# A change to a kernel

A Trainium2 kernel in raw Bass. Each change is traced through the code before it is run; then its result is given, and at the end why.

## The inputs

From the reference program:

~~~python
D_MODEL = 1024
BATCH = 1
SEQ = 256
DEPTH = 2
EPS = 1e-6
GRID_W = 64
D_MIX = D_MODEL
HEAD_DIM = 64
ATT_HEADS = (D_MIX // 2) // HEAD_DIM
ATT_KV_HEADS = 2
ATT_GROUP = ATT_HEADS // ATT_KV_HEADS
ATT_WIDTH = ATT_HEADS * HEAD_DIM
KV_WIDTH = ATT_KV_HEADS * HEAD_DIM
ATT_SCALE = HEAD_DIM ** -0.5
Q_BLOCK = 128
ROPE_THETA = 10000.0
ROPE_AXIS_DIM = HEAD_DIM // 2
HGRN_WIDTH = D_MIX // 4
HGRN_DK = 64
HGRN_DV = 64
HGRN_HEADS = HGRN_WIDTH // HGRN_DV
HGRN_CHUNK = 16
CONV_WIDTH = D_MIX - ATT_WIDTH - HGRN_WIDTH
CONV_KERNEL = 31
CONV_PAD = (CONV_KERNEL - 1) // 2
D_FF = 4 * D_MODEL
IN_COLS = ATT_WIDTH + 2 * KV_WIDTH + 5 * HGRN_WIDTH + 2 * CONV_WIDTH
N_A_LAYERS = DEPTH // 2
N_B_LAYERS = DEPTH - N_A_LAYERS
DN_ALPHA = (2.0 * DEPTH) ** 0.25
DN_BETA = (8.0 * DEPTH) ** -0.25
LN_EPS = 1e-5
HEAD_NORM_EPS = 1e-6
MIX_WIDTH = D_MODEL
MEM_LEN = 256
MEM_HEADS = 4
MEM_HEAD_DIM = D_MODEL // 16
MEM_WIDTH = MEM_HEADS * MEM_HEAD_DIM
GLA_HEADS = 4
GLA_GATE_RANK = 16
def setup_inputs(seed=0):
    out = dict(first_inputs(seed))
    for name, value in second_inputs(seed + 1).items():
        if name != "x":
            out[name + "_2"] = value
    return out
def setup_inputs(seed=0):
    import zlib
    import numpy as np
    out = dict(_drawn_inputs(seed))
    spreads = {}
    factors = {'q_norm': 5.952,
     'k_norm': 6.797,
     'conv_ln_b': 4.442,
     'a_b_gate_2': 8.0,
     'a_norm_g_2': 21.918}
    for name, (base, spread) in spreads.items():
        noise = np.random.default_rng([zlib.crc32(name.encode()), seed]).standard_normal(out[name].shape)
        drawn = base * np.exp(spread * noise) if base else spread * noise
        out[name] = jnp.asarray(drawn.astype(out[name].dtype))
    for name, factor in factors.items():
        out[name] = (out[name] * factor).astype(out[name].dtype)
    return out
~~~

## The kernel

This version passes the check below. Parts that the changes do not touch are left out, as marked.

~~~python
from contextlib import ExitStack
import numpy as np
import concourse.bass as bass
from concourse import mybir
F32 = mybir.dt.float32
BF16 = mybir.dt.bfloat16
F32R = mybir.dt.float32r
I32 = mybir.dt.int32
U32 = mybir.dt.uint32
ALU = mybir.AluOpType
# ... lines 11 to 16 stand in the diff
KT = D // P
DEPTH = 2
HP = 2048
SLOTS = 4
HEAD = 64
EPS = 1e-6
LN_EPS = 1e-5
HEADS = 4
LEVELS = 7
STEPS = LEVELS + 2
DIAGS = 12
TAPS_AT = [4, 4, 5, 4, 4, 4, 3, 3]
CONV_K = 31
CONV_PAD = 15
D_FF = 4096
GLA_H, GLA_K, GLA_V, GLA_C = 4, 96, 192, 64
MEM_H = 4
SLOT_H = 6
GROUPS = 3
DN_ALPHA = (2.0 * DEPTH) ** 0.25
NEG = -1.0e30
KEYS = 128
PH = 8
TOPK = 16
FULL, NARROW = 4, 4
CANDS = FULL * TOPK + (TOPK - FULL) * NARROW
PAIRS = KEYS // 2
AHEAD = 32
UNIT = 4
UNITS = TOK // UNIT
TABLE_AT = 12
TABLE_END = 24
GROUPS_IN = 2 * KT * (TABLE_END - TABLE_AT)
HOT = 2
STORE = 32
STORES = TOK // STORE
UPS = STORE // UNIT
GB = 8
GSTEPS = GB // 2
GLOADS = KEYS // GB
POOL_LO = 6
N_MEM = 2 * DEPTH
N_IN, N_OUT, N_UP, N_DOWN = 10, 4, 16, 16
N_FIRST = [N_IN + N_OUT + 1 + N_UP + N_DOWN + (1 if l == 0 else 0) for l in range(DEPTH)]
N_MIX2, N_WQ, N_DENSE, N_SHARED = [11, 10], 8, 2 * PAIRS, 6
N_OUT2 = [N_OUT + 1, N_OUT]
N_SECOND = [N_MIX2[l] + N_OUT2[l] + N_WQ + N_DENSE for l in range(DEPTH)]
HP_FIRST = [0, N_FIRST[0]]
HP_SHARED = sum(N_FIRST) + N_SECOND[0]
HP_SECOND = [sum(N_FIRST), HP_SHARED + N_SHARED]
HP_DENSE = [HP_SECOND[l] + N_MIX2[l] + N_OUT2[l] + N_WQ for l in range(DEPTH)]
HP_MEM = [HP_FIRST[0] + N_IN + N_OUT, HP_FIRST[1] - 1, HP_FIRST[1] + N_IN + N_OUT, HP_SECOND[0] + N_MIX2[0] + N_OUT]
N_HP = HP_SECOND[1] + N_SECOND[1]
def u_at(s):
    return s if s < AHEAD else 2 * s - AHEAD + 1
def units_at(s, q0, q1):
    g = 2 * KT * (s - TABLE_AT)
    return range(UNITS * (g + q0) // GROUPS_IN, UNITS * (g + q1) // GROUPS_IN) if TABLE_AT <= s < TABLE_END else range(0)
def v_at(s):
    return AHEAD + 2 * s if s < PAIRS - AHEAD else PAIRS + s
CONST = {}
_c = 0
for _n, _w in (("ident", 128), ("iota", 128), ("zero", 128), ("blk", 128), ("ones", 128), ("rot", 128),
               ("cos", 256), ("sin", 256), ("gscan", 64)):
    CONST[_n] = (_c, _c + _w)
    _c += _w
N_CONST = _c
PAR = {}
_c = 0
for _n, _w in (("norm_mix", 8), ("norm_mlp", 8), ("qg", 1), ("kg", 1), ("ng", 2), ("cw", 62), ("cb", 2),
               ("lng", 2), ("lnb", 2)):
    PAR[_n] = (_c, _c + _w)
    _c += _w
N_PAR = _c
class Steps:
    def __init__(self, eng, own):
        self.eng, self.own, self.count = eng, own, {}
    def mark(self, ins, s=None, n=1):
        s = self.own if s is None else s
        self.count[s.name] = self.count.get(s.name, 0) + n
        ins.then_inc(s, n)
        return self.count[s.name]
    def step(self, ins, s=None):
        s = self.own if s is None else s
        self.eng.wait_ge(s, self.mark(ins, s))
def build(nc, stream, x_in, mem_in, const_in, par_in, lb_in, par2_in, wg2_in, mask_in, lev_in, rows_in, sk_in, out):
    ctx = ExitStack()
    with ctx:
        sems = {}
        def sem(name):
            if name not in sems:
                sems[name] = ctx.enter_context(nc.semaphore(name))
            return sems[name]
        cursor = [(nc.sbuf_base + 63) // 64 * 64]
        end = nc.sbuf_usable_end // 64 * 64
        def at(name, shape, dt=F32, off=None):
            size = int(np.prod(shape[1:])) * (2 if dt == BF16 else 4)
            o = cursor[0] if off is None else off
            if off is None:
                cursor[0] += (size + 63) // 64 * 64
            assert o + size <= end, (name, o + size, end)
# ... lines 118 to 126 stand in the diff
        X = at("x", [P, TT, D])
        mix0 = cursor[0]
        LBS = at("lbs", [P, 16], off=end - 64)
        PR = at("pr", [P, DEPTH, N_PAR], off=end - 64 - 704)
        LB = at("lb", [P, DEPTH, 2, 2, 2], off=end - 64 - 704 - 64)
        top = end - 64 - 704 - 64
        E = at("e", [P, 2, 2 * TOK])
        F = at("f", [P, 2, 2 * TOK])
        MIXF = at("mixf", [P, KT, TOK], off=mix0)
        KS = at("ks", [P, 2, 2 * TOK])
        QS = at("qs", [P, 2, 2 * TOK])
        Q = at("q", [P, 2 * TOK])
        VR = at("vr", [P, TT, 256])
        GT = at("gt", [P, 2 * TOK])
        AC = at("ac", [P, 2 * TOK])
        EG = at("eg", [P, 2 * TOK])
        UP = at("up", [P, 2, TOK + 2 * CONV_PAD])
        W = at("w", [P, 2 * TOK])
        XX = at("xx", [P, 2, 2 * TOK])
        TB = at("tb", [P, 2 * TOK])
        ACC = at("acc", [P, 2 * TOK])
        SCN = at("scn", [P, 2 * TOK])
        TOT = [at("tot0", [P, 2, TOK]), at("tot1", [P, 2, TOK // 2])]
        SS = at("ss", [P, 2, 2, 512])
        DG = at("dg", [P, DIAGS, P])
        QK = at("qk", [P, 5, TOK])
        VA = at("va", [P, TT, P])
        r1 = cursor[0]
        QK2 = at("qk2", [P, 5, TOK])
        QK3 = at("qk3", [P, 5, TOK])
        LEV = at("lev", [P, LEVELS, 2, 64], off=top - 4 * LEVELS * 128)
        assert cursor[0] <= top - 4 * LEVELS * 128, (cursor[0], top)
        XS = at("xs", [P, TT, D], off=r1)
        PM = at("pm", [P, 3, 2, TOK], off=r1)
# ... lines 161 to 174 stand in the diff
        def par(l, name, i=0, n=1):
            c = PAR[name][0] + i
            return PR[:, l, c:c + n]
        def flat(t):
            return t.rearrange("p a b -> p (a b)")
        def halves(t, m):
            return t.rearrange("p (b s m) -> p b s m", s=2, m=m)
        cursor[0] = mix0
        ROWS = at("rows", [P, 2, D])
        MIX2 = at("mix2", [P, KT, TOK])
        KVL = at("kvl", [P, 1024])
        QM = at("qm", [P, 2, TOK])
        PM2 = at("pm2", [P, 2, 2, TOK])
        PT2 = at("pt2", [P, 2, 2, TOK])
        both = cursor[0]
        GO2 = at("go2", [P, TT, 768], off=both)
        GSQ = at("gsq", [P, GLA_V], off=both + 6144)
        GQ = at("gq", [P, 4, TOK])
        GK = at("gk", [P, 4, TOK])
        GV = at("gv", [P, TT, 768])
        GR = at("gr", [P, TT, 768])
        LG = at("lg", [P, 4, TOK])
        KTD = at("ktd", [P, 4, TOK], off=cursor[0] - 4096)
        GO = at("go", [P, TT, 768], off=cursor[0] - 4096)
        RG = at("rg", [P, TT, 768], off=cursor[0] + 2048)
        B = at("b", [P, 4, TOK])
        KE = at("ke", [P, 4, TOK])
        SM = at("sm", [P, 4, TOK], off=cursor[0] - 4096)
        QTD = at("qtd", [P, 4, TOK])
        QA = at("qa", [P, 4, 2 * GLA_C], off=both + 24576)
        QB = at("qb", [P, 4, GLA_C], off=both + 24576 + 2048)
        AT0 = at("at0", [P, 4, TOK])
        AT1 = at("at1", [P, 4, P])
        GM = at("gm", [P, P])
        WG2 = at("wg2", [P, 4 * GLA_K])
        P2 = at("p2", [P, 16])
        BL = at("bl", [P, 16])
        assert cursor[0] <= end
        EXA = at("exa", [P, 4, TOK], off=both - 8192)
        EXB = at("exb", [P, 4, TOK], off=both - 4096)
        cursor[0] = both
        QD = at("qd", [P, GROUPS * SLOT_H, TOK])
        KD = at("kd", [P, SLOT_H, TOK])
        VD = at("vd", [P, TT, 768])
        DM = at("dm", [P, TT, GROUPS * TOK])
        S3 = at("s3", [P, 2, GROUPS * TOK])
        PD = at("pd", [P, 2, 2, TOK])
        PTD = at("ptd", [P, 2, TOK])
        assert cursor[0] <= end
        x0 = mix0 - 8192
        slot = 2048
        topk0 = x0 + TABLE_AT * slot
        cursor[0] = topk0
        TFX = at("tfx", [P, 2, TT * PH, TOPK, TOPK], BF16, off=topk0)
        QP = at("qp", [P, 2 * PH, TOK])
        CD2 = at("cd2", [P, PH, CANDS], off=cursor[0])
        EQ = at("eq", [P, TT * PH, TOPK, TOPK], BF16, off=cursor[0] + 8192)
        SC = at("sc", [P, TT, 2 * PH, KEYS])
        S2 = at("s2", [P, TT, 2 * PH, KEYS], off=cursor[0])
        cd0 = cursor[0]
        CD = at("cd", [P, TT, PH, CANDS])
        BK = at("bk", [P, 4, TT * PH * TOPK], U32)
        BF = at("bf", [P, 4, TT * PH * TOPK])
        WIDE = at("wide", [P, TT * PH * TOPK])
        assert cursor[0] <= cd0 + 16384
        cursor[0] = cd0 + 16384
        TS = at("ts", [P, TT, 2 * PH, TOPK])
        TI = at("ti", [P, TT, 2 * PH, TOPK], U32)
        TF = at("tf", [P, TT, 2 * PH, TOPK])
        BS = at("bs", [P, TT * PH, TOPK])
        GX = at("gx", [P, TT * PH, TOPK])
        BJ = at("bj", [P, TT, PH, TOPK], U32)
        JF = at("jf", [P, 2, TT * PH, TOPK], BF16)
        GSUM = at("gsum", [P, TT * PH])
        SEL = at("sel", [P, 3, TT, PH * TOPK])
        SK = at("sk", [P, 2, KEYS])
        assert cursor[0] <= end
        free0 = cst0 + 4 * CONST["blk"][0]
        IOT = at("iot", [P, TOPK, TOPK], BF16, off=free0)
        PB = at("pb", [P, 2, TOK], off=free0 + 512)
        PF = at("pf", [P, TOK], off=free0 + 512 + 2048)
        assert free0 + 512 + 3072 <= cst0 + 4 * CONST["gscan"][0]
        NPF = at("npf", [P, UNITS], off=cst0 + 4 * CONST["gscan"][0])
        H = at("h", [P, AHEAD, 512], off=x0)
        STG = at("stg", [P, 2, KEYS, STORE], off=x0 + TABLE_END * slot)
# ... lines 260 to 265 stand in the diff
        cursor[0] = hot0
        OB = [at(f"ob{i}", [P, UNIT, KEYS]) for i in range(HOT)]
        OA = [at(f"oa{i}", [P, UNIT, KEYS]) for i in range(HOT)]
        assert cursor[0] <= end
        tab = [nc.dram_tensor(f"gate_table{l}", [STORES, KEYS, KEYS * STORE], F32).ap() for l in range(DEPTH)]
        x_scr = nc.dram_tensor("x_scratch", [P, TT, D], F32).ap()
        PS = [ctx.enter_context(nc.psum_tensor(f"lin{i}", [P, 512], F32)) for i in range(4)]
        M = [ctx.enter_context(nc.psum_tensor(f"m{i}", [P, 512], F32)) for i in range(4)]
        SB, TB2, OB2 = [M[0], M[1], PS[0]], [PS[2], PS[3]], [M[2], M[3]]
        mem_scr = nc.dram_tensor("mem_kv_scratch", [DEPTH, P, 1024], F32).ap()
        memt_scr = nc.dram_tensor("mem_turned_scratch", [2, P, KT * TOK], F32R).ap()
        raw_loaded = [sem(f"raw_loaded{i}") for i in range(SLOTS)]
        bank_free = [sem(f"bank_free{i}") for i in range(4)]
        hi_ready, lo_ready, hp_used = sem("hi_ready"), sem("lo_ready"), sem("hp_used")
        read_out = [True] * N_HP
        for l in range(DEPTH):
            for i in range(N_DOWN - 4):
                read_out[HP_FIRST[l] + N_IN + N_OUT + 1 + N_UP + i] = False
            for i in range(N_DENSE):
                read_out[HP_DENSE[l] + i] = False
        def reads_before(i):
            return sum(read_out[j] for j in range(i % 4, i, 4))
        def evicted(eng, i, it=0):
            eng.wait_ge(bank_free[i % 4], reads_before(i) + 1 + it)
        def tap_product(i):
            return (EG, AC)[i % 4 // 2][:, 256 * (i % 2):256 * (i % 2) + 256]
        block = ctx.enter_context(nc.Block())
        @block.sync
        def _(sp):
            sp.dma_start(X[:], x_in.rearrange("(t p) d -> p t d", p=P)).then_inc(sem("x_loaded"), 16)
            for i in range(SLOTS):
                if i == 1:
                    sp.wait_ge(sem("x_loaded"), 16)
                sp.dma_start(RAW[:, i, :], stream[i]).then_inc(raw_loaded[i], 16)
            rounds = N_HP // SLOTS
            with sp.Fori(1, rounds) as g:
                for i in range(SLOTS):
                    sp.wait_ge(lo_ready, g * SLOTS + (i + 1 - SLOTS))
                    sp.dma_start(RAW[:, i, :], stream[g * SLOTS + i]).then_inc(raw_loaded[i], 16)
            for i in range(SLOTS * rounds, N_HP):
                sp.wait_ge(lo_ready, i + 1 - SLOTS)
                sp.dma_start(RAW[:, i % SLOTS, :], stream[i]).then_inc(raw_loaded[i % SLOTS], 16)
            sp.wait_ge(sem("x_final"), 1)
            sp.dma_start(out.rearrange("(t p) d -> p t d", p=P), X[:]).then_inc(sem("out_stored"), 16)
            sp.wait_ge(sem("out_stored"), 16)
        def eight_heads_act(act, a, l, extra, between):
            def exps(n):
                g = 8 * l + n
                c = 16 + 8 * (n % 4)
                act.wait_ge(sem("nb_ready"), g + 1)
                if n >= 3:
                    act.wait_ge(sem("pt_done"), g - 2)
                for qt in range(2):
                    ins = act.activation(PM[:, n % 3, qt, :], SB[n % 3][:, 256 * qt:256 * qt + 256], ACT.Exp, scale=HEAD ** -0.5,
                                         bias=SMALL[:, c + 2 + qt:c + 3 + qt], accum_out=SMALL[:, c + 4 + qt:c + 5 + qt])
                a.mark(ins, sem("exp_ready"))
            def out_(n):
                act.wait_ge(sem("pv_done"), 8 * l + n + 1)
                o = 64 * (n // 4)
                a.mark(act.activation(MIXF[o:o + 64, n % 4, :], OB2[n % 2][o:o + 64, 0:256], ACT.Copy), sem("o_ready"))
            exps(0)
            exps(1)
            for n in range(8):
                g = 8 * l + n
                act.wait_ge(sem("pt_done"), g + 1)
                if n >= 2:
                    act.wait_ge(sem("pv_done"), g - 1)
                a.mark(act.activation(flat(PT[:, n % 2, :, :]), TB2[n % 2][:], ACT.Copy), sem("pt_ready"))
                if n + 2 < 8:
                    exps(n + 2)
                extra(n)
                if n >= 1:
                    out_(n - 1)
                between(n)
            out_(7)
            act.wait_ge(sem("o_ready"), 8 * l + 8)
        def attention_act(act, a, g0, heads, scale, dst, part, PM=PM, PT=PT, between=lambda n: None, panel=lambda n: None):
            def tail(n):
                g = g0 + n
                act.wait_ge(sem("pt_done"), g + 1)
# ... lines 346 to 368 left out
        def _(act):
# ... lines 370 to 395 left out
            def rms_rows(junk):
                for tt in range(TT):
                    a.step(act.activation(junk[:, tt, :], X[:, tt, :], ACT.Square, accum_out=SMALL[:, tt:tt + 1]))
                rstd(SMALL[:, 2:4], SMALL[:, 0:2], D, EPS, sem("row_rstd"))
# ... lines 400 to 405 left out
            def mem_evict(g):
                i = HP_MEM[g]
                act.wait_ge(hp_used, i + 1)
                act.activation(KVM[g][:], PS[i % 4][:], ACT.Copy).then_inc(bank_free[i % 4], 1)
                evicted(act, i)
                act.dma_start(mem_scr[g // 2][:, 512 * (g % 2):512 * (g % 2) + 512], KVM[g][:]).then_inc(sem("kvm_stored"), 16)
            act.wait_ge(sem("x_loaded"), 16)
            for l in range(DEPTH):
# ... lines 414 to 503 left out
                if l == 0:
                    for kp in range(4):
                        act.wait_ge(sem("mt_done"), kp + 1)
                        a.mark(act.activation(flat(MEMH[:, 2 * kp:2 * kp + 2, :]), M[kp][:], ACT.Copy), sem("memh_ready"))
# ... lines 508 to 511 left out
                rms_rows(XS2)
# ... lines 513 to 516 left out
                with act.Fori(0, N_UP // 4) as it:
                    for u in range(4):
                        hi(h1 + u + 3, it)
                        act.wait_ge(hp_used, h1 + u + 1 + it * 4)
                        act.wait_ge(sem("hid_ready"), 16 * l + u + 1 + it * 4)
                        act.activation(RB[:, u % 2, :], PS[(h1 + u) % 4][:], ACT.Relu).then_inc(bank_free[(h1 + u) % 4], 1)
                        evicted(act, h1 + u, it)
                        act.activation(flat(HH[:, bass.ds(it * 8 + 2 * u, 2), :]), RB[:, u % 2, :],
# ... lines 525 to 527 left out
            for l in range(DEPTH):
# ... lines 529 to 736 left out
                act.wait_ge(sem("kvm_stored"), 16 * N_MEM)
                for s in range(AHEAD):
                    turns = units_at(s, 0, 2 * KT)
# ... lines 740 to 830 left out
        def _(dve):
# ... lines 832 to 881 left out
            dve.memset(UP[:], 0.0).then_inc(sem("hid_ready"), 2)
            for l in range(DEPTH):
# ... lines 884 to 905 left out
                def step(st):
# ... lines 907 to 911 left out
                    for j in range(2):
# ... lines 913 to 916 left out
                        elif st <= LEVELS:
# ... lines 918 to 922 left out
                    if not 1 <= st <= LEVELS:
# ... lines 924 to 926 left out
                    for d in range(2):
                        tot = F[:, d, :] if n == 0 else TOT[(n - 1) % 2][:, d, 0:2 * TOK >> n]
                        tot = tot.rearrange("p (b s) -> p b s", s=2)
                        dve.wait_ge(sem("qs_ready"), 2 * ((LEVELS + 1) * l + n) + d + 1)
                        if st < LEVELS:
# ... lines 932 to 1010 left out
                if l == 0:
                    for kp in range(4):
                        dve.wait_ge(sem("memh_ready"), kp + 1)
                        m = slice(2 * kp, 2 * kp + 2)
                        v.mark(dve.tensor_tensor(flat(MEML[:, m, :]), M[kp][:], flat(MEMH[:, m, :].bitcast(F32)), ALU.subtract), sem("meml_ready"))
                residual(h0 + N_IN)
                h1 = h0 + N_IN + N_OUT + 1
                norm_rows(XS2, 2 * l + 2)
                xl_evict(1 + 2 * l, lambda k: par(l, "norm_mlp", k))
                lo_to(h1 + 3)
                with dve.Fori(0, N_UP // 4) as it:
                    for u in range(4):
                        lo(h1 + u + 3, it)
                        dve.wait_ge(bank_free[(h1 + u) % 4], reads_before(h1 + u) + 1 + it)
                        dve.tensor_tensor(SQ[:], RB[:, u % 2, :], RB[:, u % 2, :], ALU.mult).then_inc(sem("hsq2"), 1)
# ... lines 1026 to 1028 left out
                        dve.tensor_tensor(flat(HL[:, at_, :]), SQ[:], flat(HH[:, at_, :].bitcast(F32)), ALU.subtract)\
                           .then_inc(sem("hid_ready"), 1)
                        dve.wait_ge(sem("hid_ready"), 16 * l + u + 3 + it * 4)
                        if u == 3:
                            dve.wait_ge(sem("kvm_stored"), 16 * (2 * l + 1))
                            dve.wait_ge(sem("memt_stored"), 32)
# ... lines 1035 to 1067 left out
            for l in range(DEPTH):
# ... lines 1069 to 1305 left out
                for s in range(TABLE_AT, TABLE_END):
                    turns = units_at(s, 0, 2 * KT)
# ... lines 1308 to 1343 left out
        def _(pool):
# ... lines 1345 to 1359 left out
            turned = [t[:].rearrange("p k t -> p (k t)") for t in (MEMH, MEML)]
            add_products(0)
            pool.wait_ge(sem("memh_ready"), 4)
            pool.dma_start(memt_scr[0], turned[0]).then_inc(sem("memt_stored"), 16)
            pool.wait_ge(sem("meml_ready"), 4)
            pool.dma_start(memt_scr[1], turned[1]).then_inc(sem("memt_stored"), 16)
            pool.wait_ge(sem("memt_stored"), 32)
            for g in range(1, N_MEM):
# ... lines 1368 to 1391 left out
        def _(pe):
# ... lines 1393 to 1412 left out
            def half(i, modes, it=0, hh=XH, hl=XL, k0=0, first=True, last=True, between=lambda c: None, inst=None):
# ... lines 1414 to 1418 left out
                wh, wl = (t[s][:].rearrange("p (k n) -> p k n", k=KT) for t in (HI, LO))
                if modes == "rr":
                    for tt in range(TT):
                        if tt == 1:
                            between(0)
                        for k in range(KT):
                            operand(tt == 0, k)
                            ins = three(b[:, 256 * tt:256 * tt + 256], hh[:, k0 + k, P * tt:P * tt + P], hl[:, k0 + k, P * tt:P * tt + P],
                                        wh[:, k, :], wl[:, k, :], first and k == 0 and (last or tt == 0), last and k == KT - 1, skip_group_check=not (first and last))
                else:
                    for c, mode in enumerate(modes):
# ... lines 1430 to 1432 left out
                        if mode == "c":
                            for k in range(KT):
                                operand(c == 0, k)
                                ins = three(b[:, 256 * c:256 * c + 256], wh[:, k, n], wl[:, k, n], hh[:, k, :], hl[:, k, :], k == 0, k == KT - 1)
                        else:
                            for tt in range(TT):
                                for k in range(KT):
                                    ins = three(b[:, 256 * c + P * tt:256 * c + P * tt + P], hh[:, k, P * tt:P * tt + P], hl[:, k, P * tt:P * tt + P],
                                                wh[:, k, n], wl[:, k, n], k == 0, k == KT - 1)
                ins.then_inc(hp_used, 1)
                between(1)
            def wide(i, i0, n, hh, hl, k0, first, last, low={}):
                pe.wait_ge(lo_ready, i + 1)
                wh, wl = (t[i % SLOTS][:].rearrange("p (k n) -> p k n", k=KT // 2) for t in (HI, LO))
                for tt in range(TT):
# ... lines 1448 to 1450 left out
                    for k in (2, 3, 0, 1):
                        if k in low and tt == 0:
                            pe.wait_ge(sem("mix_low1"), low[k])
                        ins = three(PS[j % 4][:], hh[:, k0 + k, P * tt:P * tt + P], hl[:, k0 + k, P * tt:P * tt + P], wh[:, k, :], wl[:, k, :],
# ... lines 1455 to 1487 left out
            def mem_panel(g):
                pe.wait_ge(*((sem("meml_ready"), 4) if g == 0 else (sem("memt_loaded"), 32 * g)))
                half(HP_MEM[g], "rr" if g % 2 else "cc", hh=MEMH, hl=MEML)
            for l in range(DEPTH):
# ... lines 1492 to 1495 left out
                def products(st):
                    if st == 0:
                        pe.wait_ge(sem("ksum_ready"), l + 1)
                    else:
                        pe.wait_ge(sem("qs_ready"), 2 * ((LEVELS + 1) * l + st))
                        pe.wait_ge(sem("hsm_ready"), 2 * (STEPS * l + st))
                    last = [None, None]
                    for d in range(2):
                        for ht in range(2):
                            for tt in range(TT):
                                for j in range(2):
                                    o, c = slice(64 * j, 64 * j + 64), 256 * ht
                                    to = M[j][:, 256 * d + P * ht:256 * d + P * ht + P]
                                    if 1 <= st <= LEVELS:
# ... lines 1510 to 1518 left out
                def values(st):
                    pe.wait_ge(sem("hsm_ready"), 2 * (STEPS * l + st + 1))
                    last = [None, None]
                    for d in range(2):
                        for ht in range(2):
                            for tt in range(TT):
                                for j in range(2):
                                    o, c, h = slice(64 * j, 64 * j + 64), 256 * ht, 2 * ht + j
                                    sc = SS[:, st % 2, j, 256 * d + P * ht:256 * d + P * ht + P]
                                    if 1 <= st <= LEVELS:
# ... lines 1529 to 1532 left out
                                    elif tt == 0:
                                        query = c + P * (d if st == 0 else 1 - d)
                                        last[j] = pe.matmul(M[3][o, query:query + P], VR[:, d, 64 * h:64 * h + 64], sc, start=(st == 0 and d == 0 and ht == 0),
                                                            stop=(st > LEVELS), skip_group_check=True)
# ... lines 1537 to 1648 left out
                transposes(1 + 2 * l, XS2, lambda: pe.wait_ge(sem("rows_ready"), 2 * l + 2), 2)
# ... lines 1650 to 1653 left out
                for u in range(N_DOWN):
                    pe.wait_ge(sem("hid_ready"), 16 * l + 2 * (u // 2) + 4)
                    wide(h2 + u, h2, u % 2, HH, HL, 4 * (u // 2), u < 2, u >= N_DOWN - 2)
            k96 = slice(0, GLA_K)
            for l in range(DEPTH):
# ... lines 1659 to 1777 left out
                else:
# ... lines 1779 to 1813 left out
                    def out_half(u, tt):
# ... lines 1815 to 1820 left out
                        wh, wl = (t[(o + u) % SLOTS][:].rearrange("p (k n) -> p k n", k=KT // 2) for t in (HI, LO))
                        for k in range(KT // 2):
# ... lines 1823 to 1883 left out
                def expert_in(i, b, ready, it=0, between=lambda q: None):
# ... lines 1885 to 1887 left out
                    wh, wl = (t[(d0 + i) % SLOTS][:].rearrange("p (k n) -> p k n", k=KT) for t in (HI, LO))
                    for c in range(2):
                        n = slice(P * c, P * c + P)
                        for k in range(KT):
                            between(KT * c + k)
                            ins = three(b[:, 256 * c:256 * c + 256], wh[:, k, n], wl[:, k, n], XH[:, k, :], XL[:, k, :], k == 0, k == KT - 1)
# ... lines 1894 to 1933 left out
def _half_panels(w):
    n = w.shape[1]
    return w.reshape(KT, P, n // 256, 256).transpose(2, 1, 0, 3).reshape(n // 256, P, HP)
# ... lines 1937 to 1966 left out
    at = np.concatenate([[0], np.cumsum(sizes)])
# ... lines 1968 to 1998 left out
def layout_second(inp):
# ... lines 2000 to 2005 left out
    pad = np.zeros((D, 2 * GLA_H, P), np.float32)
    pad[:, :, :GLA_K] = wa[:, :2 * n_qk].reshape(D, 2 * GLA_H, GLA_K)
    pad[:, 0, GLA_K:GLA_K + 16] = wa[:, gate0:gate0 + 16]
    a_in = np.concatenate([pad.reshape(D, -1), wa[:, gate0 + 16:], wa[:, 2 * n_qk:gate0]], axis=1)
    wb, n_q = f("b_w_in_2")[0], GROUPS * SLOT_H * P
    b_in = np.concatenate([wb[:, n_q:], wb[:, :n_q].reshape(D, GROUPS, SLOT_H, P).transpose(0, 2, 1, 3).reshape(D, n_q)], axis=1)
    for l, w_in in enumerate([a_in, b_in]):
# ... lines 2013 to 2019 left out
        u = f("peer_u_2")[l].reshape(KEYS, PAIRS, 2, KT, P).transpose(1, 4, 3, 2, 0).reshape(PAIRS, P, HP)
        v = f("peer_v_2")[l].reshape(KEYS, PAIRS, 2, D).transpose(1, 0, 2, 3).reshape(PAIRS, P, HP)
# ... lines 2022 to 2032 left out
def _level_masks():
    j, c = np.arange(P)[:, None], np.arange(64)[None, :]
    m = [[(j // (2 << n) == c >> n) & ((j >> n) % 2 == d) for d in range(2)] for n in range(LEVELS)]
    return np.ascontiguousarray(np.array(m, np.float32).transpose(2, 0, 1, 3).reshape(P, LEVELS * 128))
# ... lines 2037 to 2041 left out
def kernel(**inputs):
# ... lines 2043 to 2052 left out
    out = nc.dram_tensor("out", (TOK, D), F32, kind="ExternalOutput").ap()
# ... lines 2054 to 2056 left out
    return np.asarray(r.results[0]["out"]).reshape(1, TOK, D)
~~~

## The check

Each version is built for the chip and then run in the instruction-level simulator with its race detector on. The run must end, and the outputs must be finite and agree with the reference within bounds. A version can fail by a data race, a semaphore race, a deadlock, NaN or inf, wrong values, a read of memory that it has not written, or a refusal by the build. The simulator fills memory that was never written with NaN and refuses most reads of bytes that still belong to an earlier tile. The race detector takes semaphore waits and drains, with what follows from them, as order. Queue order serves between TensorE's matmuls and transposes, except in the row-tile case below; on another engine it does not order a compute instruction's write after an earlier compute instruction's read, whatever the distance. It also counts as data races, when nothing orders them, two engines on one PSUM bank and 32-partition quadrant, reads included; two matmuls from different row tiles of one tiling mode into one bank and quadrant; and two Pool instructions in which different Q7 cores both read or both write the same 16 partitions, the cores being counted from each operand's start partition. A wait on an engine's compute instruction covers its earlier compute instructions. Most reads of SBUF or PSUM bytes last written under another tensor's name are refused, padding included.

## Change 1, to the kernel above

~~~diff
--- before.py
+++ after.py
@@ -11,6 +11,7 @@
 ACT = mybir.ActivationFunctionType
 AX = mybir.AxisListType
 P = 128
+LOW = 128
 TOK = 256
 TT = TOK // P
 D = 1024
@@ -118,9 +119,12 @@
             return nc.alloc_sbuf_tensor_at(name, list(shape), dt, offset=o)
         RAW = at("raw", [P, SLOTS, HP])
         HI = [at(f"hi{i}", [P, HP], F32R) for i in range(SLOTS)]
+        cursor[0] += LOW
         LO = [at(f"lo{i}", [P, HP], F32R) for i in range(SLOTS)]
+        cursor[0] += 192 - LOW
         XH = at("xh", [P, KT, TOK], F32R)
         XL = at("xl", [P, KT, TOK], F32R)
+        cursor[0] += 256 - LOW
         cst0 = cursor[0]
         CST = at("cst", [P, N_CONST])
         SMALL = at("small", [P, 112])
@@ -161,14 +165,14 @@
         PT = at("pt", [P, 2, 2, TOK], off=r1 + 6144)
         MEMR = at("memr", [P, TT, D], off=mix0 + 8192)
         MEMH = at("memh", [P, KT, TOK], F32R, off=mix0 + 40960)
-        MEML = at("meml", [P, KT, TOK], F32R, off=mix0 + 49152)
-        KVM = [at(f"kvm{i}", [P, 512], off=mix0 + (57344 if i < 3 else 8192)) for i in range(N_MEM)]
+        MEML = at("meml", [P, KT, TOK], F32R, off=mix0 + 49152 + LOW)
+        KVM = [at(f"kvm{i}", [P, 512], off=mix0 + (57344 + LOW if i < 3 else 8192)) for i in range(N_MEM)]
         HH = at("hh", [P, 32, TOK], F32R, off=mix0)
-        HL = at("hl", [P, 32, TOK], F32R, off=mix0 + 32768)
-        RB = at("rb", [P, 2, 2 * TOK], off=mix0 + 65536)
-        SQ = at("sq", [P, 2 * TOK], off=mix0 + 65536 + 4096)
-        XS2 = at("xs2", [P, TT, D], off=mix0 + 65536)
-        assert mix0 + 65536 + 8192 <= top - 4 * LEVELS * 128
+        HL = at("hl", [P, 32, TOK], F32R, off=mix0 + 32768 + LOW)
+        RB = at("rb", [P, 2, 2 * TOK], off=mix0 + 65536 + LOW)
+        SQ = at("sq", [P, 2 * TOK], off=mix0 + 65536 + LOW + 4096)
+        XS2 = at("xs2", [P, TT, D], off=mix0 + 65536 + LOW)
+        assert mix0 + 65536 + LOW + 8192 <= top - 4 * LEVELS * 128
         def cst(name):
             a, b = CONST[name]
             return CST[:, a:b]
@@ -260,6 +264,7 @@
         cursor[0] = x0 + AHEAD * slot
         hot0 = x0 + TABLE_END * slot + 2 * 4 * KEYS * STORE
         AH = [at(f"ah{i}", [P, 512], F32R) for i in range(2)]
+        cursor[0] += LOW
         AL = [at(f"al{i}", [P, 512], F32R) for i in range(2)]
         G = [at(f"g{i}", [P, STORES, GB, STORE]) for i in range(2)]
         assert cursor[0] <= end
~~~

### Trace

1. The diff, hunk by hunk.
- Hunk 1 adds `LOW = 128`.
- Hunk 2 adds 128 bytes before `LO`, 64 after it and 128 after `XL`, so `cst0`, `X`, `mix0` and what is derived from them move up 320 bytes.
- Hunk 3 moves `MEML`, `KVM[0..2]`, `HL`, `RB`, `SQ` and `XS2` up a further 128 relative to `mix0`. `MEMH`, `MEMR`, `HH` and `KVM[3]` keep their offsets. The assert gains `LOW`.
- Hunk 4 adds 128 bytes between `AH` and `AL`, so `AL` and `G` move.
- No semaphore, PSUM bank or shape changes.

2. Does the space still suffice? Bytes before `mix0`: RAW, HI and LO take 3 × 32768 = 98304; XH and XL 16384; pads 320; CST 1344 × 4 = 5376; SMALL 448; X 8192. The sum is base + 129024.
First layout, from `mix0`: E, F, KS, QS 16384; Q, VR, GT, AC, EG 10240 (26624); UP 2304 (28928); W 2048 (30976); XX 4096 (35072); TB, ACC, SCN 6144 (41216); TOT 3072 (44288); SS 8192 (52480); DG 6144 (58624); QK 5120 (63744); VA 1024, so `r1` = `mix0`+64768; QK2 and QK3 end at 75008.
The Trainium skill gives about 208 KiB usable, 212992. Then `top - 3584` is 212992 − 832 − 3584 = 208576, against 204032 + base. This holds for a small base.

3. Other layouts. The hunk 3 assert reaches 65536 + 128 + 8192 = 73856, below 75008. The GLA layout ends at 30720 + 45184 = 75904 and the dense attention layout at 79872. The top-k layout ends at `x0`+88128. `G` ends at `x0` + 65536 + 4096 + 128 + 4096 + 16384 = `x0`+90240, which is `mix0`+82048, or 211072 + base. That leaves 1920 bytes less the base, where 2368 stood before. The base is not printed. A refusal needs a base in a narrow window, and nothing printed points to one.

4. Are the new starts legal? Every added amount is a multiple of 64 and every dtype here is 4 bytes, so element alignment holds. `LO`, `XH` and `XL` are addressed by name, and no printed line assumes that `LO` touches `HI`.

5. Hunk 3 overlaps, before the change, relative to `mix0`. `HL` covered 32768 to 65536 with 1024 bytes per k. `MEMH` at 40960 to 49152 was exactly k = 8..15. `MEML` at 49152 was exactly k = 16..23. `KVM` at 57344 was k = 24, 25.

6. The same after the change. `HL` covers 32896 to 65664. `MEML` starts at 49280, and (49280 − 32896)/1024 = 16, still k = 16..23. `KVM` starts at 57472, and 24576/1024 = 24, still k = 24, 25. `MEMH` still starts at 40960, and (40960 − 32896)/1024 = 7.875. `HL` k = 7 spans 40064 to 41088, so its last 128 bytes are now the first 128 bytes of `MEMH`: k = 0, tokens 0 to 31. This overlap is new.

7. Who touches those bytes in layer 0? ACT writes `MEMH` and marks `memh_ready`. The Pool queue reads it with `pool.dma_start(memt_scr[0], turned[0]).then_inc(sem("memt_stored"), 16)`. PE reads it in `mem_panel(0)`. DVE writes `HL` k = 7 in the up loop.

8. The DVE loop by hand, l = 0, it = 0. ACT's matching slice is `bass.ds(it * 8 + 2 * u, 2)`. The definition of DVE's `at_` is left out, but its subtraction pairs `HL[:, at_]` with `HH[:, at_]`, and each trip handles one 512-wide `SQ`, which is two k.
- u = 0 writes k 0, 1; u = 1 writes k 2, 3; u = 2 writes k 4, 5, ending at 39040. All are clear of `MEMH`.
- u = 3 writes k 6, 7, up to 41088. After this write come `dve.wait_ge(sem("hid_ready"), ...)` and then `if u == 3:` with the waits `kvm_stored` 16 and `memt_stored` 32.
- it = 1, u = 0 writes k 8, 9, after those waits.
The guard was placed for an overlap starting at k = 8. The write of k = 7 now precedes it.

9. Does another wait order the DMA read before that write? The earlier DVE waits include `memh_ready` (ACT's increment, before the DMA), `bank_free` (ACT/DVE evictions fed by PE), `hsq2` and `hid_ready`. None is an increment of the Pool DMA. In the printed lines, completion of that DMA is visible only through `memt_stored`, which DVE waits on after the u = 3 write. PE's gate for panel 0 is `meml_ready` 4, raised by DVE, so it does not carry the DMA either. The DMA page of the Trainium skill says the completion semaphore is the ordering a kernel author has. Lines 1026 to 1028 and parts of `residual` and `norm_rows` are left out; the printed guard is the only one shown.

10. Does PE's read of `MEMH` in panel 0 also conflict? HP_MEM[0] = 14 precedes up panel h1+3 = 18, whose eviction gates the u = 3 product. The Trainium skill has matmuls completing in program order, so that wait chain covers panel 0. The DMA read is the unprotected one.

11. Would the reload for g = 1 land on unread `HL`? k = 7 is consumed by down panels u = 2, 3, earlier than k = 8..15. Any wait covering the later panels covers it. The Pool waits themselves are left out.

12. Neighbours of `RB`, `SQ` and `XS2`: `HL` ends at 65664 where `RB` and `XS2` begin; `SQ` spans 69760 to 71808. `LEV` lies beyond 75008. These stay disjoint.

13. Hunk 4. `G[0]` is now `x0`+73856 to 82048, while `hot0` is `x0`+81920, so its last 128 bytes overlap `OB[0]`. Previously it ended exactly at `hot0`. The loads and waits are in left-out lines, so this stays a secondary risk.

14. Weighing. The build appears to fit. The first fault met is in layer 0's MLP: the DVE write of `HL` k = 7 against the DMA read of `MEMH` bytes 0 to 127, unordered because `memt_stored` is waited on one write too late. The DMA is probably long finished in simulated time, so values would likely survive, but a detector going by semaphore order should report it. The forecast is a data race.

Verdict before the run: it fails with a data race (chance of passing: 7 in 100).

### Result

The version failed with a data race.

~~~text
RaceCondition: Single-core race (core 0)
WRITE(hl_102) without proper synchronization with prior op READ(memh_95) that updates memt_stored to 16, but this WRITE only waited on memt_stored >= 0. The prior op is SDMA packets on SWDGE queue 0 (qPoolDynamic) engines 0,1,2,3,4,5,6,7,8,9,10,11,12,13,14,15 (#2 on engine 0).
Prior Instruction I-8221 :  PL DMACopy wait:S[memh_ready]>=4 out=[dt.float32r@mem_turned_scratch_set:[[2048, 128], [1, 2048]]] in=[dt.float32r@memh_95_set:[[2048, 128], [1, 2048]]] queue=qPoolDynamic mode=Copy oob_is_err=True cce_op=AluOpType.bypass single_packet=False ant_dge_precooked=False  update:S[memt_stored]+=16
Current Instruction I-4592 : DVE TensorTensor out=[dt.float32r@hl_102_set:R[DVE_tmp_4601][[8192, 128], [1, 512]]] in=[dt.float32@sq_104_set:[[512, 128], [1, 512]], dt.float32@hh_101_set:R[DVE_tmp_4599][[8192, 128], [1, 512]]] op=AluOpType.subtract  update:S[hid_ready]++1
~~~

## Trying a fix

Steps 6 to 9 found it: hl_102's k = 7 write only waited on memt_stored >= 0, while the Pool DMA reading memh_95 raises it to 16. MEMH alone missed LOW; shifting it restores k = 8..15. Step 13's G[0]/OB[0] overlap is the same slip, mended through hot0.

~~~diff
--- before.py
+++ after.py
@@ -165,5 +165,5 @@
         PT = at("pt", [P, 2, 2, TOK], off=r1 + 6144)
         MEMR = at("memr", [P, TT, D], off=mix0 + 8192)
-        MEMH = at("memh", [P, KT, TOK], F32R, off=mix0 + 40960)
+        MEMH = at("memh", [P, KT, TOK], F32R, off=mix0 + 40960 + LOW)
         MEML = at("meml", [P, KT, TOK], F32R, off=mix0 + 49152 + LOW)
         KVM = [at(f"kvm{i}", [P, 512], off=mix0 + (57344 + LOW if i < 3 else 8192)) for i in range(N_MEM)]
@@ -263,5 +263,5 @@
         STG = at("stg", [P, 2, KEYS, STORE], off=x0 + TABLE_END * slot)
         cursor[0] = x0 + AHEAD * slot
-        hot0 = x0 + TABLE_END * slot + 2 * 4 * KEYS * STORE
+        hot0 = x0 + TABLE_END * slot + 2 * 4 * KEYS * STORE + LOW
         AH = [at(f"ah{i}", [P, 512], F32R) for i in range(2)]
         cursor[0] += LOW
~~~

MEMH then spans 41088 to 49280, ending where MEML starts, so the first HL write on it follows the memt_stored wait. OB and OA move to x0+82048 through 90240, matching G[1] and adding nothing to the space total. Risks: OB[0] now touches GSUM and the start of SEL, and MEML's last 128 bytes lie over RG, whose waits are left out. Both were probably consumed earlier, so a pass is likely. Chance of passing: 77 in 100.

The patched version passed the check.

The race is gone and the fault cured: `MEMH` and `HL` share whole k slices again, with no order added and nothing of the change given up. The need of the `hot0` hunk is unproven. "Both were probably consumed earlier" guesses at left-out waits. The patched version was not run on a chip.

## Why change 1 failed

The rule that decides the case comes from the message and from the DMA page of the Trainium skill: a DMA's completion semaphore is what orders it. In the passing kernel `MEMH` began exactly at k = 8, which is likely first written on the next trip, behind the wait.

A chip could be harmed too. No wait holds DVE's write back for this DMA, so a late DMA read could store `HL` data in `memt_scr`, from which the later memory panels are loaded. How often that happens on a chip was not run.

The trace in hindsight. The forecast was right, by the real cause. Steps 6, 8 and 9 decided it. One statement is false. Step 4 says "every dtype here is 4 bytes", but the shifted buffers include BF16 ones such as `IOT` and `TFX`; their alignment holds all the same. Step 8 inferred `at_` from left-out lines; the message's 512-wide write supports it. Step 9 rested partly on left-out lines, and the wait count in the message settles it. The space doubt of step 3 is settled: the version built. Step 13's overlap of `G[0]` with `OB[0]` is real; the patched version removes it.

To carry over. When a change shifts some of several overlaid buffers, recompute in bytes which slice of the large buffer now meets each small one, and check that the wait guarding the reuse still comes before the first write to that slice.
